# A change to a kernel

A Trainium2 kernel in raw Bass. Each change is traced through the code before it is run; then its result is given, and at the end why.

## The inputs

From the reference program:

~~~python
D_MODEL = 1024
BATCH = 1
SEQ = 512
DEPTH = 2
DEC_BATCH = 8
DEC_SEQ = 4
PAST_LEN = 4096
PAGE_SIZE = 128
N_A_LAYERS = DEPTH // 2
N_B_LAYERS = DEPTH - N_A_LAYERS
CONV_WIDTH = 31
D_FF = 4 * D_MODEL
N_HEADS = 8
QK_NOPE_DIM = 128
QK_ROPE_DIM = 64
V_HEAD_DIM = 128
Q_LORA = 768
KV_LORA = 256
ROPE_BASE = 10000.0
Q_BLOCK = 128
RMS_EPS = 1e-6
LN_EPS = 1e-5
ATTN_SCALE = (QK_NOPE_DIM + QK_ROPE_DIM) ** -0.5
kernel_name = 'yoco_conformer_conv_mla_decoder_step'
_drawn_inputs = setup_inputs
def setup_inputs(seed: int = 0) -> dict:
    key = jax.random.key(seed)
    ks = iter(jax.random.split(key, 40))
    f32 = jnp.float32
    n_pages = PAST_LEN // PAGE_SIZE
    n_used = DEC_BATCH * n_pages
    n_phys = (n_used * 5) // 4
    def nrm(shape, scale):
        return jax.random.normal(next(ks), shape, f32) * scale
    def gain(shape):
        return 1.0 + nrm(shape, 0.05)
    na, nbl = N_A_LAYERS, N_B_LAYERS
    d = D_MODEL
    page_table = jax.random.permutation(next(ks), n_phys)[:n_used].reshape(DEC_BATCH, n_pages).astype(jnp.int32)
    return {
        'x_prompt': nrm((BATCH, SEQ, d), 1.0),
        'x_sample': nrm((DEC_BATCH, DEC_SEQ, d), 1.0),
        'state_conv': nrm((na, DEC_BATCH, CONV_WIDTH - 1, d), 0.5),
        'cache_ckv': nrm((n_phys, PAGE_SIZE, KV_LORA), 1.0),
        'cache_kpe': nrm((n_phys, PAGE_SIZE, QK_ROPE_DIM), 1.0),
        'page_table': page_table,
        'g_mix': gain((DEPTH, d)),
        'g_ffn': gain((DEPTH, d)),
        'w_up': nrm((DEPTH, d, D_FF), d ** -0.5),
        'w_down': nrm((DEPTH, D_FF, d), 0.5 * D_FF ** -0.5),
        'w_pw1': nrm((na, d, 2 * d), d ** -0.5),
        'b_pw1': nrm((na, 2 * d), 0.02),
        'w_dw': nrm((na, CONV_WIDTH, d), CONV_WIDTH ** -0.5),
        'b_dw': nrm((na, d), 0.02),
        'g_cln': gain((na, d)),
        'b_cln': nrm((na, d), 0.02),
        'w_pw2': nrm((na, d, d), d ** -0.5),
        'b_pw2': nrm((na, d), 0.02),
        'g_kv_in': gain((d,)),
        'w_dkv': nrm((d, KV_LORA), d ** -0.5),
        'g_ckv': gain((KV_LORA,)),
        'w_kr': nrm((d, QK_ROPE_DIM), d ** -0.5),
        'w_uk': nrm((KV_LORA, N_HEADS, QK_NOPE_DIM), KV_LORA ** -0.5),
        'w_uv': nrm((KV_LORA, N_HEADS, V_HEAD_DIM), KV_LORA ** -0.5),
        'w_dq': nrm((nbl, d, Q_LORA), d ** -0.5),
        'g_q': gain((nbl, Q_LORA)),
        'w_uq': nrm((nbl, Q_LORA, N_HEADS * QK_NOPE_DIM), Q_LORA ** -0.5),
        'w_qr': nrm((nbl, Q_LORA, N_HEADS * QK_ROPE_DIM), Q_LORA ** -0.5),
        'w_o': nrm((nbl, N_HEADS * V_HEAD_DIM, d), (N_HEADS * V_HEAD_DIM) ** -0.5),
        'g_final': gain((d,)),
    }
def setup_inputs(seed=0):
    import zlib
    import numpy as np
    out = dict(_drawn_inputs(seed))
    spreads = {}
    factors = {'cache_ckv': 2.77,
     'cache_kpe': 5.254,
     'b_pw1': 2.716,
     'b_cln': 4.382,
     'b_pw2': 2.711,
     'g_q': 8.0}
    for name, (base, spread) in spreads.items():
        noise = np.random.default_rng([zlib.crc32(name.encode()), seed]).standard_normal(out[name].shape)
        drawn = base * np.exp(spread * noise) if base else spread * noise
        out[name] = __import__('jax').numpy.asarray(drawn.astype(out[name].dtype))
    for name, factor in factors.items():
        out[name] = (out[name] * factor).astype(out[name].dtype)
    return out
~~~

## The kernel

This version passes the check below. Parts that the changes do not touch are left out, as marked.

~~~python
from contextlib import ExitStack
import concourse.bass as bass
import numpy as np
from concourse import mybir
F32 = mybir.dt.float32
F32R = mybir.dt.float32r
I32 = mybir.dt.int32
ALU = mybir.AluOpType
ACT = mybir.ActivationFunctionType
AX = mybir.AxisListType
P = 128
D = 1024
DC = D // P
NP = 512
NB, NT = 8, 4
NS = NB * NT
T = NP + NS
HALF = T // 2
# ... lines 19 to 40 left out
NH = 8
ROPE = 64
QL, KL = 768, 256
QC, KC = QL // P, KL // P
PAST, PAGE = 4096, 128
PAGES = PAST // PAGE
RPC = 8
CK = P * RPC
# ... lines 49 to 56 stand in the diff
SK = CK // 2
NSC = NCH // 2
SPB = CPS // 2
TURNED = 2 * NH
# ... lines 61 to 66 stand in the diff
ROPE_BASE = 10000.0
VEC, at = {}, 0
for name, n in (("g_mix0", DC), ("g_ffn0", DC), ("g_kv", DC), ("g_mix1", DC), ("g_ffn1", DC), ("g_final", DC),
                ("b_pw1", 2 * DC), ("b_dw", DC), ("g_cln", DC), ("b_cln", DC), ("b_pw2", DC), ("g_ckv", KC),
                ("g_q", QC), ("w_dw", DC * TAPS)):
    VEC[name] = at
    at += n
NVEC = at
# ... lines 75 to 80 left out
    def __init__(self, eng, sem, lag=0, n=0):
        self.eng, self.sem, self.n = eng, sem, n - lag
# ... lines 83 to 86 left out
class Unit:
    def __init__(self, kind, n, nk, block=None, col=0, c=0, m=P, k0=0):
        self.kind, self.n, self.nk, self.block, self.col, self.c, self.m, self.k0 = kind, n, nk, block, col, c, m, k0
def plan():
    units, blocks = [], []
    def block(name, n, k, cols, dmas=1):
        blocks.append(dict(name=name, n=n, k=k, cols=cols, dmas=dmas, last=None))
        return len(blocks) - 1
    def pairs(kind, count, name=None, key=lambda c: c):
        for c in range(0, count, 2):
            b = block(name or kind, key(c), DC, 2 * P)
            units.extend([Unit(kind, c + j, DC, b, j * P) for j in range(2)])
    def mlp(layer):
        pairs("up", DC, f"up{layer}", lambda c: (0, c))
        for q in range(PAIRS):
            f, c = q // (DC // 2), q % (DC // 2) * 2
            g = layer * PAIRS + q
            b = block(f"up{layer}", (f + 1, c), DC, 2 * P)
            units.extend([Unit("part", g, KH, b, 0), Unit("sum", g, KH, c=1), Unit("part", g, KH, b, 0, k0=KH),
                          Unit("part", g, KH, b, P, k0=KH)] + [Unit("sum", g, KH, c=c) for c in (0, 3, 2)])
            b = block(f"down{layer}", (f, c), DC, 2 * P)
            units.extend([Unit("half", g, KH, b, j * P, k0=k0) for j in range(2) for k0 in (0, KH)])
        pairs("down", DC, f"down{layer}", lambda c: (FB - 1, c))
    for c in range(DC):
        b = block("pw1", c, DC, 2 * P)
# ... lines 112 to 115 left out
    units.append(Unit("kr", 0, DC, block("kr", 0, DC, P, 2), 0))
# ... lines 117 to 119 left out
    for n in range(NH // 2):
        units.append(Unit("qr", n, QC, block("qr", n, QC, P), 0))
        b = block("uq", 2 * n, QC, 2 * P)
# ... lines 123 to 131 left out
    for u, x in enumerate(units):
        if x.block is not None:
            blocks[x.block]["last"] = u
        wide = 1 if x.kind in ("part", "sum", "half", "uk", "uv") else 2
        place += place % wide
        x.place = place % 4
        x.after = None if held[x.place] is None else max(held[x.place:x.place + wide] + [units[u - 1].after or 0])
# ... lines 139 to 142 left out
        if x.kind not in ("part", "sum") and not (x.kind == "half" and x.k0 == 0):
# ... lines 144 to 150 left out
def decoder_program(nc, xT, hist, vecs, diags, cons, rope_tab, rows0, page_rows, page_table, cache_ckv, cache_kT, k_pages, x_keep, w_pw1, w_pw2, w_up, w_down,
                    w_dkv, w_kr, w_dq, w_uq, w_qr, w_uk, w_ukT, w_uv, w_o,
                    o_y, o_convp, o_convs, o_ckv, o_kpe):
    units, blocks = plan()
# ... lines 155 to 159 left out
    U_WO = at_u["wo", 0, 0]
    ML = [U_PW2 + DC, U_WO + DC]
    MB = [units[m].block for m in ML]
    LU = [m + DC for m in ML]
    QB = units[at_u["qr", 0, 0]].block
# ... lines 165 to 168 left out
    with ExitStack() as ctx:
        def sb(name, shape, dt=F32, to=ctx):
            return to.enter_context(nc.sbuf_tensor(name, shape, dt))
        def sem(name):
            return ctx.enter_context(nc.semaphore(name))
        turn_mem = ExitStack()
        rq = sb("rq", [P, NH // 4, 2, NP], F32R, turn_mem)
        ss = sb("ss", [P, SK], F32, turn_mem)
# ... lines 177 to 182 stand in the diff
        shift_mem.close()
        mh, ml = sb("mh", [P, DC, T], F32R), sb("ml", [P, DC, T], F32R)
        raw = sb("raw", [P, 2, DC * 2 * P])
        wh, wl = sb("wh", [P, 2, D], F32R), sb("wl", [P, 2, D], F32R)
        nat3_mem = ExitStack()
        nat3 = sb("nat3", [P, RPC * KL], F32, nat3_mem)
        nat3_mem.close()
        t0, t1 = sb("t0", [P, T]), sb("t1", [P, T])
        sq = sb("sq", [P, 2, T])
        onew_mem = ExitStack()
        onew = sb("onew", [P, 2, KL], F32, onew_mem)
        onew_mem.close()
# ... lines 195 to 197 left out
        qs = sb("qs", [P, KC + 2, NB, NS])
        eps = sb("eps", [P, 3])
        v_new = sb("v_new", [NS, KL])
        k_new = sb("k_new", [P, 3, NS])
        rows = sb("rows", [P, NB, CPS], I32)
        r0 = sb("r0", [P, CPS], I32)
        pages = sb("pages", [NB, PAGES], I32)
        tap_mem = ExitStack()
# ... lines 206 to 208 left out
        tap_mem.close()
        wuv = sb("wuv", [P, KC, NH, P])
        ps = ctx.enter_context(nc.psum_tensor("ps", [P, 8, 512], F32))
        first_half = ExitStack()
        xh = sb("xh", [P, DC, T], F32R, first_half)
        state_mem = ExitStack()
        sc, ss_ = sb("sc", [P, DC, HIST], F32, state_mem), sb("ss_", [P, DC, NB, HIST], F32, state_mem)
        state_mem.close()
        xl = sb("xl", [P, DC, T], F32R, first_half)
        mlp_mem = ExitStack()
        th, tl = sb("th", [P, KH, 4, HALF], F32R, mlp_mem), sb("tl", [P, KH, 4, HALF], F32R, mlp_mem)
        prep_mem = ExitStack()
        tt, bb = sb("tt", [P, 2, 4, HALF], F32, prep_mem), sb("bb", [P, 2, 2, T], F32, prep_mem)
        prep_mem.close()
        mh2, ml2 = sb("mh2", [P, DC, T], F32R, mlp_mem), sb("ml2", [P, DC, T], F32R, mlp_mem)
        ef = sb("ef", [P, HALF], F32, mlp_mem)
        mlp_mem.close()
        conv_mem = ExitStack()
# ... lines 227 to 233 left out
        conv_mem.close()
        att_mem = ExitStack()
        wukT, wuk = sb("wukT", [P, NH, KL], F32, att_mem), sb("wuk", [P, KC, NH, P], F32, att_mem)
# ... lines 237 to 240 left out
        vv = sb("vv", [P, 2, 2, 4, 2 * P], F32R, att_mem)
        pr = sb("pr", [P, 10 * P], F32, att_mem)
        stat = sb("stat", [P, 3, 4], F32, att_mem)
        kv_mem = ExitStack()
        kv, rk = sb("kv", [P, 3, T], F32, kv_mem), sb("rk", [P, T], F32, kv_mem)
        kv_mem.close()
        pth, ptl = sb("pth", [P, 10 * P], F32R, att_mem), sb("ptl", [P, 10 * P], F32R, att_mem)
        att_mem.close()
        first_half.close()
        smp_mem = ExitStack()
        nat0 = sb("nat0", [P, RPC * KL], F32, smp_mem)
        os_ = sb("os_", [P, KC, NH, NS], F32, smp_mem)
        sb("xh_rest", [P, DC * T - RPC * KL - KC * NH * NS], F32, smp_mem)
        nat1 = sb("nat1", [P, RPC * KL], F32, smp_mem)
        small_mem = ExitStack()
# ... lines 256 to 260 left out
        e_g = sb("e_g", [NS, SETS + 1, SPB, 2], F32, small_mem)
        e_m, e_d = sb("e_m", [NS, 3], F32, small_mem), sb("e_d", [NS, SETS + 1, SPB], F32, small_mem)
        e_w, e_t = sb("e_w", [NS, SETS + 1, SPB], F32, small_mem), sb("e_t", [NS, SETS + 1, SPB], F32, small_mem)
        small_mem.close()
        sb("xl_rest", [P, DC * T - RPC * KL], F32, smp_mem)
        nat2, nat4 = sb("nat2", [P, RPC * KL], F32, smp_mem), sb("nat4", [P, RPC * KL], F32, smp_mem)
        kp = sb("kp", [P, 2, RPC * ROPE], F32, smp_mem)
        sb("rope_rest", [P, 2 * T - 2 * RPC * ROPE], F32, smp_mem)
# ... lines 269 to 274 stand in the diff
        yo = sb("yo", [P, DC, T], F32, last_mem)
        last_mem.close()
        s_vec, s_con, s_hist, s_idx, s_att = (sem(n) for n in ("s_vec", "s_con", "s_hist", "s_idx", "s_att"))
        s_x = [sem(f"s_x{i}") for i in range(4)]
        w_in = [sem("w_in0"), sem("w_in1")]
        w_first, s_wdw = sem("w_first"), sem("s_wdw")
        w_hi, w_lo = sem("w_hi"), sem("w_lo")
        mm, freed = sem("mm"), sem("freed")
# ... lines 283 to 298 left out
        state_out = sem("state_out")
        rot, cos_out, rq_out = sem("rot"), sem("cos_out"), sem("rq_out")
        kcopy = sem("kcopy")
        vn_mm, k_hi, v_hi = sem("vn_mm"), sem("k_hi"), sem("v_hi")
        sc_mm, sc_max, pr_exp, pr_out = sem("sc_mm"), sem("sc_max"), sem("pr_exp"), sem("pr_out")
        pt_mm, pt_hi, pt_lo = sem("pt_mm"), sem("pt_hi"), sem("pt_lo")
        pv_mm, pv_hi, pv_lo = sem("pv_mm"), sem("pv_hi"), sem("pv_lo")
        qa_mm = sem("qa_mm")
# ... lines 307 to 312 stand in the diff
        s_pages = sem("s_pages")
        kt_mm, kt_act, kt_dve = sem("kt_mm"), sem("kt_act"), sem("kt_dve")
        ks_mm, ks_max, ks_exp = sem("ks_mm"), sem("ks_max"), sem("ks_exp")
        kp_mm, kp_out = sem("kp_mm"), sem("kp_out")
        ko_mm, ko_out = sem("ko_mm"), sem("ko_out")
        n_mm, n_max, n_exp, n_pt, n_out = (sem(n) for n in ("n_mm", "n_max", "n_exp", "n_pt", "n_out"))
        zeros = sem("zeros")
        e_in, e_diff, e_exp, e_fold, e_sum, e_mm, e_out = (
# ... lines 321 to 329 left out
        dve_low = (U_PW2 + 2, U_WO + 2, LD[1] + DC - 1)
# ... lines 331 to 333 left out
        PARTS = (slice(0, 2 * P), slice(2 * P, T))
        PART_BLOCKS = ((0, 1), (2, 3, 4))
        PART_ROOTS = (slice(0, 2), slice(2, 5))
# ... lines 337 to 339 left out
        SQUARES = sum(NORMS) - 2
        def last_out(i, h):
            return ps[:, bank_of(LD[1] + DC - 2 + i) + h, 0:PARTS[h].stop - PARTS[h].start]
        def last_square(i, h):
            return sq[:, (SQUARES + i) % 2, PARTS[h]]
        def mask_prompt(i):
            return con[:, CON["mask"] + 384 - P * i:CON["mask"] + 512]
        def latents(j):
            return (nat0, nat1, nat2, nat3, nat4, nat5, nat6)[NAT_SLOT[j]][:, :]
        def rotaries(j):
            m = KEY_SLOT[j]
# ... lines 351 to 357 stand in the diff
            same = [k for k in range(j) if slots[k] == slots[j]]
            return same[-1] if same else None
        def fills(slots, j):
            return sum(slots[k] == slots[j] for k in range(j + 1))
        def rotary_stack(n):
            return (xh[:, QC + n, 0:NP], xl[:, QC + n, 0:NP]) if n < 2 else (rq[:, n - 2, 0, :], rq[:, n - 2, 1, :])
        mask_new = con[:, CON["maskn"]:CON["maskn"] + 2 * NS].rearrange("p (a b) -> p a b", a=2)
        def halves(ap):
# ... lines 366 to 372 left out
        TA, TB = slice(0, HALF), slice(HALF, T)
# ... lines 374 to 380 left out
        def f32(ap):
            return ap.bitcast(F32)
# ... lines 383 to 391 left out
        blocks5 = [slice(j * P, (j + 1) * P) for j in range(4)] + [slice(T - P, T)]
# ... lines 393 to 396 left out
        def folded_at(b):
            return ps[:, 3, KL:KL + KC * NS] if b < NH // SPB - 1 else ps[:, 5, 0:KC * NS]
        def scores_at(i, par):
            return ps[:, 2 + par, (1 - par) * KL:(1 - par) * KL + SK // 2] if i < NH else ps[:, 3 + par, 0:SK // 2]
        def all_scores(i):
            flat = ps[:, :, :].rearrange("p a b -> p (a b)")
            return flat[:, 2 * 512 + KL:2 * 512 + KL + SK].rearrange("p (a b) -> p a b", a=2) if i < NH else ps[:, 3:5, 0:SK // 2]
        def probs_at(i):
            return ps[:, 2 if i < NH - 1 else 5, :]
        def values_at(i):
            return ps[:, 3, KL:2 * KL] if i < NH - 1 else ps[:, 6, 0:KL]
# ... lines 408 to 410 left out
        TGROUPS = [slice(0, 4 * P), slice(4 * P, 7 * P), slice(7 * P, 10 * P)]
# ... lines 412 to 418 left out
        def weight_raw(u):
# ... lines 420 to 424 left out
            if un.kind == "sum":
                return wsum[:, un.c, :, :]
            b = blocks[un.block]
            if b["name"] == "pw1":
                return raw[:, un.block % 2, :].rearrange("p (j c m) -> p j c m", j=2, c=DC)[:, un.col // P, :, :]
            place = raw[:, un.block % 2, 0:b["k"] * b["cols"]].rearrange("p (c m) -> p c m", c=b["k"])
            return place[:, un.k0:un.k0 + un.nk, un.col:un.col + P]
        def pair_raw(layer, q):
            n = MB[layer] + DC // 2 + 2 * q
            place = raw[:, n % 2, :].rearrange("p (c m) -> p c m", c=DC)
            return (place[:, 0:KH, 0:P], place[:, KH:DC, 0:P], place[:, 0:KH, P:2 * P], place[:, KH:DC, P:2 * P])
        PROJ = [at_u["uq", h, 0] for h in range(NH)]
# ... lines 437 to 439 left out
        block = ctx.enter_context(nc.Block())
        @block.sync
        def _(sp):
            def place_of(n):
                b = blocks[n]
                return raw[:, n % 2, 0:b["k"] * b["cols"]].rearrange("p (c m) -> p c m", c=b["k"])
            def load(n):
                b, name, i = blocks[n], blocks[n]["name"], blocks[n]["n"]
                if n >= 2:
                    sp.wait_ge(w_lo, blocks[n - 2]["last"] + 1)
                    un = units[blocks[n - 2]["last"]]
                    if un.kind == "part":
                        sp.wait_ge(w_sum_dve, 2 * un.n + 2)
                        sp.wait_ge(w_sum_pool, 2 * un.n + 2)
                if name == "pw1":
                    sp.dma_start(raw[:, n % 2, :], w_pw1[i]).then_inc(w_in[n % 2], 16)
                    return
                if name == "kr":
                    parts = [(j * ROPE, w_kr) for j in range(2)]
                elif name[:2] == "up":
                    parts = [(0, w_up[int(name[2])][:, i[0] * D + i[1] * P:i[0] * D + (i[1] + 2) * P])]
                elif name[:4] == "down":
                    parts = [(0, w_down[int(name[4])][i[0] * D:(i[0] + 1) * D, i[1] * P:(i[1] + 2) * P])]
                elif name == "dkv":
                    parts = [(0, w_dkv)]
                else:
                    w = dict(pw2=w_pw2, dq=w_dq, uq=w_uq, qr=w_qr, wo=w_o)[name]
                    parts = [(0, w[:, i * P:i * P + b["cols"]])]
                for col, w in parts:
                    sp.dma_start(place_of(n)[:, :, col:col + w.shape[1]],
                                 w.rearrange("(c p) m -> p c m", p=P)).then_inc(w_in[n % 2], 16)
            def sequence_page(n):
# ... lines 472 to 478 stand in the diff
                last = before(KEY_SLOT, j)
                if last is None:
                    sp.wait_ge(pv_mm, NH)
                else:
                    sp.wait_ge(ks_mm, last // 2 + 1)
                sp.wait_ge(k_seq[j // CPS], 16 * PAGES)
                sp.dma_start(rotaries(j), k_pages[j, :, 0, :]).then_inc(k_late[KEY_SLOT[j]], 16)
            def shift(c):
# ... lines 487 to 495 left out
            def first_block(j):
                at = slice(units[j].col * DC, (units[j].col + P) * DC)
                sp.dma_start(raw[:, 0, at], w_pw1[0, :, at]).then_inc((w_first, w_in[0])[j], 16)
# ... lines 499 to 507 left out
            load(1)
# ... lines 509 to 513 left out
            load(2)
            load(3)
            shift(0)
            for n in range(4, MB[0] + FB * DC - 2):
                if n < DC + 3:
                    shift(n - 3)
                if n == units[U_PW2].block + 3:
# ... lines 521 to 523 left out
                load(n)
# ... lines 525 to 533 left out
            load(MB[0] + FB * DC - 2)
            sp.dma_start(wuv[:, :, :, :], w_uv.rearrange("(c p) h v -> p c h v", p=P)).then_inc(s_att, 16)
            sp.dma_start(wukT[:, :, :], w_ukT).then_inc(s_att, 16)
            load(MB[0] + FB * DC - 1)
            for n in range(MB[0] + FB * DC, units[U_WO].block):
                if blocks[n]["name"] == "qr" and blocks[n]["n"] == 0:
                    sp.wait_ge(freed, units[LD[0] + DC - 1].done)
                    sp.dma_start(x_keep, x[:, :, :]).then_inc(x_kept, 16)
                    sp.wait_ge(src, FB * DC + 3)
                    sp.dma_start(o_ckv, kv[:, 0:KC, :]).then_inc(s_out, 16)
                    sp.dma_start(o_kpe, kv[0:ROPE, KC, :]).then_inc(s_out, 16)
                load(n)
                if n < QB:
                    for i in range(LATE_PAGES):
                        sequence_page(EARLY_PAGES * (MB[0] + FB * DC - DC - 5) + LATE_PAGES * (n - MB[0] - FB * DC) + i)
            last_pages = list(range(EARLY_PAGES * (MB[0] + FB * DC - DC - 5) + LATE_PAGES * (QB - MB[0] - FB * DC), NB * PAGES))
            for i in range(NH):
                if i > 0:
# ... lines 552 to 564 stand in the diff
            sp.wait_ge(e_mm, NB)
            sp.wait_ge(ko_mm, 1 + NSC)
            sp.dma_start(x[:, 3:DC, :], x_keep[:, 3:DC, :]).then_inc(x_back[1], 16)
            for n in range(units[U_WO].block + 3, len(blocks)):
                load(n)
            for h in range(2):
                for c in range(DC):
                    sp.wait_ge(y_out, h * DC + c + 1)
                    sp.dma_start(o_y[:, c, PARTS[h]], yo[:, c, PARTS[h]]).then_inc(s_out, 16)
            sp.wait_ge(s_out, 64 + 32 * DC)
        @block.gpsimd
        def _(pool):
            pf = nc.gpsimd
            def low(u):
# ... lines 579 to 583 left out
                pf.tensor_tensor(weight(wl, u), weight_raw(u), f32(weight(wh, u)), ALU.subtract).then_inc(w_lo, 1)
            def third_sum(layer, q):
# ... lines 586 to 590 left out
                pf.tensor_tensor(wsum[:, S3, :, :], a11, a21, ALU.subtract).then_inc(w_sum_pool, 1)
            def fourth_sum(layer, q):
                pool.wait_ge(w_sum_dve, 2 * (layer * PAIRS + q) + 2)
                a11, a12, a21, a22 = pair_raw(layer, q)
                pf.tensor_tensor(wsum[:, S4, :, :], a12, wsum[:, S2, :, :], ALU.subtract).then_inc(w_sum_pool, 1)
# ... lines 596 to 615 left out
            pf.memset(qs[64:128, KC, :, :], 0.0).then_inc(zeros, 1)
            pool.wait_ge(zeros, 1)
            pf.memset(qs[0:64, KC + 1, :, :], 0.0).then_inc(zeros, 1)
            pool.wait_ge(zeros, 2)
            pool.wait_ge(s_idx, 32)
            pf.tensor_scalar(rows[:, :, :], rows[:, :, :], float(ROWS), None, ALU.mult).then_inc(pool_at, 1)
            pool.wait_ge(pool_at, 1)
            for b in range(NB):
                pf.tensor_tensor(rows[:, b, :], rows[:, b, :], r0[:, :], ALU.add).then_inc(pool_at, 1)
# ... lines 625 to 627 left out
            for n in range(DC - LATER - 1, DC - 1):
                pool.wait_ge(sq_out, DC + n + 1)
                pool.wait_ge(sq_used, DC + n)
                pf.tensor_tensor(acc2[:, :], acc2[:, :], sq[:, (DC + n) % 2, :], ALU.add).then_inc(sq_used, 1)
            low(2 * DC)
            low(2 * DC + 1)
            for c in range(ML_POOL):
                pool.wait_ge(hi, DC + c + 1)
                pf.tensor_tensor(ml[:, c, :], v[:, c, :], f32(mh[:, c, :]), ALU.subtract).then_inc(lo, 1)
# ... lines 637 to 639 left out
            ck = cache_ckv.rearrange("n (s r) l -> (n s) (r l)", r=RPC)
            def gather(j):
                last = before(NAT_SLOT, j)
                if last is not None:
                    pool.wait_ge(ko_mm, 1 + last // 2 + 1)
                at = rows[:, j // CPS, j % CPS:j % CPS + 1]
                pf.indirect_dma_start(latents(j), None, ck, bass.IndirectOffsetOnAxis(ap=at, axis=0)
                                      ).then_inc(c_in[NAT_SLOT[j]], 16)
            def rotary_keys(j):
                pool.wait_ge(k_seq[j // CPS], 16 * PAGES)
# ... lines 650 to 661 stand in the diff
            pool.wait_ge(pool_at, 1 + NB)
            pool.wait_ge(mm, PROJ[NH - 1] + 1)
            gather(0)
            gather(1)
            pool.wait_ge(qa_mm, 1)
            gather(2)
            pool.wait_ge(kcopy, 2 + 4 * NH // 2)
            gather(3)
            pf.memset(e_g[:, SETS, :, 0], -BIG).then_inc(zeros, 1)
            pool.wait_ge(zeros, 3)
            pf.memset(e_g[:, SETS, :, 1], 0.0).then_inc(zeros, 1)
            pool.wait_ge(zeros, 4)
            for h in range(1, NH):
                low(UK[h])
# ... lines 676 to 683 stand in the diff
                    pool.wait_ge(w_lo, UK[NH - 1] + 1)
                    gather(TURNED)
                if h > 1:
                    gather(2 * h)
                    gather(2 * h + 1)
            pool.wait_ge(ks_mm, NH)
            rotary_keys(TURNED)
            rotary_keys(TURNED + 1)
            gather(TURNED + 1)
            gather(TURNED + 2)
            pool.wait_ge(pv_mm, NH)
            for j in range(TURNED + 3, NCH):
                gather(j)
            low(U_WO)
            low(U_WO + 1)
            for u in range(U_WO + 2, ML[1]):
                low(u)
            mlp(1)
        @block.scalar
        def _(act):
# ... lines 704 to 710 left out
            def high(u):
                un = units[u]
                if un.kind == "sum":
# ... lines 714 to 717 left out
                elif un.block is None:
# ... lines 719 to 721 left out
                else:
                    act.wait_ge(w_in[un.block % 2], blocks[un.block]["landed"])
# ... lines 724 to 726 left out
            def ahead(u):
                for n in FOLLOW.get(u, ()):
                    if not u < U_WO <= n:
# ... lines 730 to 741 left out
            def rotate(u):
                for k in range(3 if u == QR[0] else 4):
                    to, of = slice(32 * k, 32 * k + 32), slice(32 * (k ^ 1), 32 * (k ^ 1) + 32)
# ... lines 745 to 882 left out
            root_of(KL, 0, rk[:, :])
# ... lines 884 to 888 left out
            for part in (slice(0, 64), slice(64, P)):
                at = slice(0, 2) if part.start == 0 else slice(2, 4)
# ... lines 891 to 898 left out
            def rotary_split(n):
                src_()
                if n >= 2:
                    act.wait_ge(x_kept, 16)
# ... lines 903 to 905 left out
            def rotary_samples(n):
# ... lines 907 to 909 left out
                for e in range(2):
                    for half in range(2):
                        af.activation(
                            qs[64 * half:64 * half + 64, KC + half, :, NT * (2 * n + e):NT * (2 * n + e + 1)],
                            t0[64 * e:64 * e + 64, NP:T].rearrange("p (b t) -> p b t", t=NT),
                            ACT.Copy).then_inc(kcopy, 1)
            def project(h):
                act.wait_ge(mm, PROJ[h] + 1)
                split_hi(halves(mh[:, h, :]), acc_of(PROJ[h]))
# ... lines 919 to 921 left out
            def values_high(n, a):
# ... lines 923 to 925 left out
                af.activation(vv[:, n % 2, 0, 2 * a:2 * a + 2, :].rearrange("p a b -> p (a b)"),
                              ps[:, bank_of(u), :], ACT.Copy).then_inc(v_hi, 1)
            max_, pt_, pv_ = Seq(act, sc_max), Seq(act, pt_mm), Seq(act, pv_mm)
            def queries_s():
                act.wait_ge(qa_mm, 1)
                for c in range(KC):
                    af.activation(qs[:, c, :, :].rearrange("p b (h t) -> p h b t", t=NT),
                                  ps[:, 3, c * NH * NS:(c + 1) * NH * NS].rearrange("p (h b t) -> p h b t", h=NH, t=NT), ACT.Copy).then_inc(kcopy, 1)
            def keys(i, groups):
# ... lines 935 to 941 stand in the diff
                for i in (3, 2, 1, 0):
                    max_()
                    p = pr[:, POFF[i]:POFF[i] + P * (i + 1)]
                    af.activation(p, p, ACT.Exp, bias=stat[:, 0, i:i + 1], scale=-1.0,
                                  accum_out=stat[:, 1, i:i + 1]).then_inc(pr_exp, 1)
            ahead(U_DQ + QC - 1)
            keys_high(0)
            act.wait_ge(freed, units[U_DQ + QC - 1].done)
# ... lines 950 to 955 left out
            af.activation(v_new[:, :], ps[0:NS, 5, 0:KL], ACT.Copy).then_inc(kcopy, 1)
# ... lines 957 to 960 left out
            ahead(PROJ[0])
            rotary_samples(0)
            project(1)
            ahead(PROJ[1])
            for n in range(1, NH // 2):
# ... lines 966 to 968 left out
                ahead(PROJ[2 * n])
                rotary_samples(n)
                project(2 * n + 1)
                ahead(PROJ[2 * n + 1])
# ... lines 973 to 1024 left out
            for i in range(NH, NSC):
# ... lines 1026 to 1033 left out
                if i == NSC - 3:
                    high(U_WO)
                    high(U_WO + 1)
# ... lines 1037 to 1039 left out
            for c in range(DC):
                new_x(U_WO + c, xh2, "g_ffn1")
# ... lines 1042 to 1067 left out
        @block.vector
        def _(dve):
# ... lines 1070 to 1382 left out
            for part, at in ((slice(64, P), 0), (slice(0, 64), 3)):
# ... lines 1384 to 1443 left out
            def project(h):
                u = PROJ[h]
# ... lines 1446 to 1450 left out
                khi_()
                df.tensor_tensor(knl[:, :], ps[:, bank_of(UK[h]), :], f32(knh[:, :]), ALU.subtract).then_inc(freed, 1)
            def values_low(n, a):
                vhi_()
                high, low_ = (vv[:, n % 2, k, 2 * a:2 * a + 2, :].rearrange("p a b -> p (a b)") for k in range(2))
                df.tensor_tensor(low_, ps[:, bank_of(UV[n][a]), :], f32(high), ALU.subtract).then_inc(freed, 1)
            sc_, exp_, pth_, pvh_ = Seq(dve, sc_mm), Seq(dve, pr_exp), Seq(dve, pt_hi), Seq(dve, pv_hi)
            def keys(i, groups):
# ... lines 1459 to 1465 stand in the diff
                return pr[:, POFF[i]:POFF[i] + P * (i + 1)]
            def softmax():
                for i in (3, 2, 1, 0):
                    sc_()
                    df.tensor_tensor_reduce(out=prob(i), in0=ps[:, SBANK[i], 0:P * (i + 1)], in1=mask_prompt(i), scale=NSC_Q[:, i:i + 1], scalar=BIG,
                                            op0=ALU.add, op1=ALU.min, accum_out=stat[:, 0, i:i + 1]).then_inc(sc_max, 1)
            def normed():
                exp_(4)
# ... lines 1474 to 1502 left out
            def spread_weights(b):
                for s in range(SETS):
                    df.tensor_scalar(wd[NS * s:NS * (s + 1), 0:SPB], e_w[:, s, :], e_m[:, 2:3], None, ALU.mult).then_inc(e_fold, 1)
                g = slice(NS * (b % SETS), NS * (b % SETS + 1))
                df.tensor_scalar(wd[g, SPB:SPB + 1], e_w[:, SETS, 0:1], e_m[:, 2:3], None, ALU.mult).then_inc(e_fold, 1)
            def weighted_sum(b):
                g = slice(NS * (b % SETS), NS * (b % SETS + 1))
# ... lines 1510 to 1528 left out
            def cached_max(i):
                dve.wait_ge(ks_mm, i + 1)
# ... lines 1531 to 1535 left out
            def new_max():
                dve.wait_ge(n_mm, 1)
                link(df.tensor_tensor(sn[:, :, :], ps[:, 3, KL:KL + 2 * NS].rearrange("p (a b) -> p a b", a=2), mask_new, ALU.min))
# ... lines 1539 to 1573 left out
            for i in range(NH, NSC):
# ... lines 1575 to 1586 left out
            values_out(NSC - 1)
# ... lines 1588 to 1590 left out
            for c in range(DC):
                if c in (0, 3):
                    dve.wait_ge(x_back[c // 3], 16)
                new_x(U_WO + c, xl2, xh2, "g_ffn1")
# ... lines 1595 to 1625 left out
        @block.tensor
        def _(pe):
# ... lines 1628 to 1634 left out
            def product(u, ah, al, fresh=False, cols=None, norm_at=None, early_at=None, low_at=None):
# ... lines 1636 to 1638 left out
                cols = cols or [(h, slice(h * HALF, (h + 1) * HALF), HALF) for h in range(2)]
                for k in range(nk):
# ... lines 1641 to 1650 left out
                    for n, (w, a) in enumerate(((hw, ah), (hw, al), (lw, ah))):
                        for bank, part, width in cols:
# ... lines 1653 to 1655 left out
            def sums():
                nsum[0] += 1
                pe.wait_ge(sq_used, sum(NORMS[:nsum[0]]))
# ... lines 1659 to 1662 left out
            def query_sums():
                nsum[0] += 1
                pe.wait_ge(sq_used, sum(NORMS[:nsum[0]]))
# ... lines 1666 to 1729 left out
            def spread(to, a):
                for j in range(5):
                    at = slice(0, P) if j < 4 else slice(P - NS, P)
# ... lines 1733 to 1818 left out
            whole = [(0, slice(0, NP), NP)]
            def keys_product(h):
                product(UK[h], kh, kl, cols=whole)
# ... lines 1822 to 1831 left out
            def scores(h):
# ... lines 1833 to 1836 left out
                for i in (3, 2, 1, 0):
                    if i == 0 and h > 0:
                        pe.wait_ge(pv_lo, h)
                    q, n = slice(i * P, (i + 1) * P), P * (i + 1)
# ... lines 1841 to 1846 left out
                    tf.matmul(out, qr, kr[:, 2 - e, 0:n], start=False, stop=True).then_inc(sc_mm, 1)
# ... lines 1848 to 1857 left out
            def outputs(h):
                pe.wait_ge(freed, units[UV[h // 2][1]].done)
                for j in range(4):
                    if j < 3:
                        pe.wait_ge(pt_lo, 3 * h + j + 1)
                    at = slice(TOFF[j], TOFF[j] + TW[j])
                    out = ps[:, 7, j * P:NP]
                    vh, vl = (vv[:, (h // 2) % 2, k, j, (h % 2) * P:(h % 2 + 1) * P] for k in range(2))
# ... lines 1866 to 1869 left out
            def queries_s():
                pe.wait_ge(freed, units[PROJ[NH - 1]].done)
                for c in range(KC):
                    for h in reversed(range(NH)):
                        g = max(h - WIDE // NS + 1, 0)
                        m = tf.matmul(ps[:, 3, (c * NH + g) * NS:(c * NH + h + 1) * NS], wukT[:, h, c * P:(c + 1) * P],
                                      acc[:, g * NS:(h + 1) * NS], start=True, stop=True)
                m.then_inc(qa_mm, 1)
            def keys(i, groups):
# ... lines 1879 to 1889 stand in the diff
                        a = latents(j)[:, (2 * q + k // 2) * KL + (k % 2) * P:(2 * q + k // 2) * KL + (k % 2 + 1) * P]
                        m = tf.transpose(keys_at(n)[:, q * P:(q + 1) * P], a, ident)
                    m.then_inc(kt_mm, 1)
            lo_(7)
            keys_product(0)
            values_product(0, 0)
            lo_(2)
            product(QR[0], xh, xl, low_at=QC - 1)
# ... lines 1898 to 1901 left out
            product(PROJ[0], xh, xl)
            product(PROJ[1], xh, xl)
            for n in range(1, NH // 2):
                product(QR[n], xh, xl)
                product(PROJ[2 * n], xh, xl)
                product(PROJ[2 * n + 1], xh, xl)
# ... lines 1908 to 1911 left out
            def rotary_scores(i):
                b = i // SPB
                if i > 0:
                    pe.wait_ge(ks_exp, i)
                if 0 < i <= NH:
                    pe.wait_ge(kp_out, i)
                    pe.wait_ge(ko_out, i)
                if SPB < i <= NH and i % SPB == 0:
                    pe.wait_ge(e_out, (i - 1) // SPB)
                for s in range(SETS):
                    j = 2 * i + s // 2
                    if s % 2 == 0:
                        if j < TURNED + 2:
                            pe.wait_ge(k_in[KEY_SLOT[j]], 16 * fills(KEY_SLOT, j))
                        else:
                            pe.wait_ge(k_late[KEY_SLOT[j]], 16 * fills(KEY_SLOT[TURNED + 2:], j - TURNED - 2))
                    for par in range(2):
                        rows_ = slice(ROPE * par, ROPE * (par + 1))
# ... lines 1930 to 1950 stand in the diff
                            m = tf.matmul(scores_at(i, par)[NS * s:NS * (s + 1)].rearrange("p (q g s) -> p q g s", q=2, s=ROWS), qs[:, c, b, :],
                                          page_order(turned_latents(2 * i + s // 2, par, c), s), start=False, stop=(c == KC - 1))
                m.then_inc(ks_mm, 1)
            def scores_new():
                for n in range(2):
                    for c in range(3):
                        m = tf.matmul(ps[:, 3, KL + n * NS:KL + (n + 1) * NS], qs[:, c, SETS * n:SETS * (n + 1), :].rearrange("p a q -> p (a q)"),
                                      k_new[:, c, :], start=(c == 0), stop=(c == 2))
# ... lines 1959 to 1965 left out
            def values_new():
                pe.wait_ge(n_out, 1)
                for n in range(2):
                    m = tf.matmul(ps[:, 3, n * KL:(n + 1) * KL], pn[:, n, :], v_new[:, :], start=True, stop=True)
# ... lines 1970 to 1974 left out
                for c in range(KC):
                    m = tf.matmul(folded_at(b)[:, c * NS:(c + 1) * NS], oc[:, (SPB * b + 1) % SETS, c * P:(c + 1) * P], ident4[:, 0:NS], start=True, stop=True)
                m.then_inc(e_mm, 1)
            def probs_turned(i):
                pe.wait_ge(ks_exp, i + 1)
                for q in range(SETS):
                    m = tf.transpose(probs_at(i)[:, q * P:(q + 1) * P], ss[:, q * P:(q + 1) * P], ident)
                m.then_inc(kp_mm, 1)
# ... lines 1983 to 1990 stand in the diff
                        r = 2 * (2 * (s % 2) + q % 2) + q // 2
                        m = tf.matmul(values_at(i)[NS * s:NS * (s + 1)], pts[:, q, NS * s:NS * (s + 1)],
                                      latents(2 * i + s // 2)[:, r * KL:(r + 1) * KL], start=(q == 0), stop=(q == SETS - 1))
                m.then_inc(ko_mm, 1)
            def out_first(u, ks):
                if ks[0] == 0:
                    begin(u)
                hw, lw = weight(wh, u), weight(wl, u)
# ... lines 1999 to 2009 left out
            for h in range(NH):
# ... lines 2011 to 2014 left out
                turned_scores(h)
# ... lines 2016 to 2028 left out
                outputs(h)
                if h == 0:
                    values_new()
                if h > SPB and h % SPB == 1:
                    pe.wait_ge(ko_out, h + 1)
                    folded(h // SPB - 1)
                probs_turned(h)
            keys(NH, (2,))
# ... lines 2037 to 2045 stand in the diff
                    out_first(U_WO, range(3))
                if i % SPB == 1:
                    folded(i // SPB - 1)
                keys(i + 1, range(5, 7))
                if i % SPB == 1:
                    pe.wait_ge(e_out, i // SPB)
                probs_turned(i)
                keys(i + 1, (7,))
            out_first(U_WO, range(3, 6))
            values(NSC - 1)
            out_first(U_WO, range(6, DC))
            out_first(U_WO + 1, range(3))
            folded(NB - 1)
            out_first(U_WO + 1, range(3, 4))
            pe.wait_ge(e_out, NB)
            pe.wait_ge(kp_out, NSC)
# ... lines 2062 to 2067 left out
            out_first(U_WO + 1, range(4, DC))
            pe.wait_ge(s_lo, 1)
            for c in range(2):
                out_second(U_WO + c)
            for c in range(2, DC):
                product(U_WO + c, mh, ml)
# ... lines 2074 to 2089 left out
            def broadcast(h):
                pe.wait_ge(f_recip, h + 1)
                for i, j in enumerate(PART_BLOCKS[h]):
                    at = slice(0, P) if j < 4 else slice(P - NS, P)
# ... lines 2094 to 2111 left out
def kernel(x_prompt, x_sample, state_conv, cache_ckv, cache_kpe, page_table, g_mix, g_ffn, w_up, w_down,
# ... lines 2113 to 2133 left out
    rows0 = np.tile((np.arange(P) % ROWS)[:, None], (1, CPS))
    table = n(page_table)
    def turn(cache, c):
        keys = n(cache).reshape(-1, ROWS, RPC // 2, 2, c, n(cache).shape[-1] // c)
        keys = keys.transpose(0, 3, 5, 4, 2, 1) if c == 1 else keys.transpose(0, 5, 3, 4, 2, 1)
        return keys.reshape(keys.shape[0], P, -1, PAGE // 2)
# ... lines 2140 to 2146 left out
    ins = dict(
# ... lines 2148 to 2150 left out
        page_rows=np.repeat(table.reshape(NB, CPS, PPC).transpose(2, 0, 1), ROWS, 0), page_table=table,
# ... lines 2152 to 2160 left out
    at = 1 + list(ins).index("cache_kT")
    aps[at:at] = [nc.dram_tensor("k_pages", (NCH, P, PIECES, PPC * PAGE // 2), F32, kind="Internal").ap(),
# ... lines 2163 to 2167 left out
    ckv = r["o_ckv"].transpose(2, 1, 0).reshape(T, KL)
    kpe = r["o_kpe"].T
    return (y[:NP][None], y[NP:].reshape(NB, NT, D),
# ... lines 2171 to 2173 left out
            ckv[NP:].reshape(NB, NT, KL), kpe[NP:].reshape(NB, NT, ROPE))
~~~

## The check

Each version is built for the chip and then run in the instruction-level simulator with its race detector on. The run must end, and the outputs must be finite and agree with the reference within bounds. A version can fail by a data race, a semaphore race, a deadlock, NaN or inf, wrong values, a read of memory that it has not written, or a refusal by the build. The simulator fills memory that was never written with NaN and refuses most reads of bytes that still belong to an earlier tile.

## Change 1, to the kernel above

~~~diff
--- before.py
+++ after.py
@@ -49,8 +49,7 @@
 CPS = PAST // CK
 NCH = NB * CPS
 CB = 7
-ORDER = (0, 2, 4, 6, 1, 3, 5, 7)
-NG = len(ORDER)
+NG = 2 * 4
 ROWS = PAGE // RPC
 PPC = PAGES // CPS
 SETS = 4
@@ -61,6 +60,10 @@
 NAT_SLOT = [j % 4 if j < TURNED else (4, 0, 1, 5, 6, 2, 3)[(j - TURNED) % CB] for j in range(NCH)]
 KEY_SLOT = [j % 2 if j < TURNED + 2 else (2, 3, 4, 5, 6, 0, 1)[(j - TURNED - 2) % CB] for j in range(NCH)]
 PIECES = 1 + 2 * KC
+LOAD_AT = TURNED + 8
+LOADED = (NCH - 4, NCH - 3, NCH - 2, NCH - 1)
+ORDERS = {i: [g for g in (0, 2, 4, 6, 1, 3, 5, 7) if 2 * i + g // 4 not in LOADED] for i in range(NH, NSC)}
+FIRST = {i: sum(len(ORDERS[k]) for k in range(NH, i)) for i in range(NH, NSC + 1)}
 SCALE = float((P + ROPE) ** -0.5)
 BIG, MASKED = 3.0e38, 1.0e35
 RMS_EPS, LN_EPS = 1e-6, 1e-5
@@ -177,6 +180,10 @@
         pts = sb("pts", [P, SETS, P], F32, turn_mem)
         oc = sb("oc", [P, SETS, KL], F32, turn_mem)
         turn_mem.close()
+        keys_mem = ExitStack()
+        keys_x = sb("keys_x", [P, RPC * KL], F32, keys_mem)
+        early_keys = sb("early_keys", [P, RPC * KL], F32, keys_mem)
+        keys_mem.close()
         x = sb("x", [P, DC, T])
         shift_mem = ExitStack()
         shifted = sb("shifted", [P, SLOTS, GROUPS, SPAN], F32, shift_mem)
@@ -269,6 +276,7 @@
         kt = sb("kt", [P, NG, SK], F32, smp_mem)
         nat5, nat6 = sb("nat5", [P, RPC * KL], F32, smp_mem), sb("nat6", [P, RPC * KL], F32, smp_mem)
         kp2 = sb("kp2", [P, CB - 2, RPC * ROPE], F32, smp_mem)
+        keys_pr = sb("keys_pr", [P, RPC * KL], F32, smp_mem)
         smp_mem.close()
         last_mem = ExitStack()
         xh2, xl2 = sb("xh2", [P, DC, T], F32R, last_mem), sb("xl2", [P, DC, T], F32R, last_mem)
@@ -307,6 +315,7 @@
         c_in = [sem(f"c_in{i}") for i in range(CB)]
         k_in = [sem(f"k_in{i}") for i in range(CB)]
         k_late = [sem(f"k_late{i}") for i in range(CB)]
+        t_late = {j: sem(f"t_late{j}") for j in LOADED}
         t_keys = [sem(f"t_keys{i}") for i in range(2)]
         x_kept, x_back = sem("x_kept"), [sem("x_back0"), sem("x_back1")]
         k_seq = [sem(f"k_seq{b}") for b in range(NB)]
@@ -351,7 +360,15 @@
             return kp[:, m, :] if m < 2 else kp2[:, m - 2, :]
         def turned_latents(j, par, c):
             n = (2 * par + c) * PPC * PAGE // 2
-            return f32(raw[:, j % 2, n:n + PPC * PAGE // 2])
+            return turned_buffer(j)[:, n:n + PPC * PAGE // 2]
+        def turned_buffer(j):
+            if j < 2:
+                return (early_keys[:, :], f32(vv[:, 1, :, :, :].rearrange("p a b c -> p (a b c)")))[j]
+            if j < NCH - 4:
+                return f32(raw[:, j // 2 % 2 if j > TURNED else j % 2, :])
+            if j < NCH - 2:
+                return (keys_x, keys_pr)[j % 2][:, :]
+            return kt[:, 4 * (j % 2):4 * (j % 2) + 4, :].rearrange("p g c -> p (g c)")
         def page_order(keys_, s):
             return keys_.rearrange("p (g q s) -> p q g s", g=PPC, s=ROWS)[:, 2 * (s % 2):2 * (s % 2) + 2]
         def before(slots, j):
@@ -472,7 +489,7 @@
                 b, p = n // PAGES, n % PAGES
                 page = sp.value_load(pages[b:b + 1, p:p + 1], min_val=0, max_val=cache_kT.shape[0] - 1)
                 j, w = n // PPC, PAGE // 2
-                np_ = PIECES if j < TURNED else 1
+                np_ = PIECES if j < TURNED or j in LOADED else 1
                 sp.dma_start(k_pages[j, :, 0:np_, n % PPC * w:(n % PPC + 1) * w],
                              cache_kT[bass.ds(page, 1), :, 0:np_, :].rearrange("n p e c -> (n p) e c")).then_inc(k_seq[b], 16)
             def rotary_keys(j):
@@ -552,13 +569,26 @@
                     sp.wait_ge(ks_mm, i)
                 for n in last_pages[i::NH]:
                     sequence_page(n)
+            def turned_keys(j):
+                sp.dma_start(turned_buffer(j), k_pages[j, :, 1:PIECES, :].rearrange("p e c -> p (e c)")).then_inc(t_late[j], 16)
             for j in range(TURNED + 2, NCH):
-                if j == NCH - 4:
+                if j == LOAD_AT:
                     sp.wait_ge(ks_mm, NH)
-                    load(units[U_WO].block)
-                    load(units[U_WO].block + 1)
+                    for k in LOADED:
+                        if k < NCH - 4:
+                            turned_keys(k)
+                    turned_keys(NCH - 4)
+                    turned_keys(NCH - 3)
                 rotary_keys(j)
-            sp.wait_ge(sc_mm, 4 * NH)
+            for k in range(2):
+                for j in LOADED:
+                    if j < NCH - 4 and j // 2 % 2 == k:
+                        sp.wait_ge(ks_mm, j // 2 + 1)
+                load(units[U_WO].block + k)
+            sp.wait_ge(ks_mm, NSC - 2)
+            turned_keys(NCH - 2)
+            turned_keys(NCH - 1)
+            sp.wait_ge(ks_mm, NSC - 1)
             sp.dma_start(x[:, 0:3, :], x_keep[:, 0:3, :]).then_inc(x_back[0], 16)
             load(units[U_WO].block + 2)
             sp.wait_ge(e_sum, NB)
@@ -650,12 +680,18 @@
                 pf.dma_start(rotaries(j), k_pages[j, :, 0, :]).then_inc(k_in[KEY_SLOT[j]], 16)
             def turned_keys(j):
                 pool.wait_ge(k_seq[j // CPS], 16 * PAGES)
-                pf.dma_start(f32(raw[:, j % 2, :]), k_pages[j, :, 1:PIECES, :].rearrange("p e c -> p (e c)")).then_inc(t_keys[j % 2], 16)
+                pf.dma_start(turned_buffer(j), k_pages[j, :, 1:PIECES, :].rearrange("p e c -> p (e c)")).then_inc(t_keys[j % 2], 16)
             for u in range(LD[0] + DC, UK[1]):
                 low(u)
+                if u == PROJ[2]:
+                    pool.wait_ge(x_kept, 16)
+                    turned_keys(0)
+                    turned_keys(1)
             pool.wait_ge(w_lo, PROJ[NH - 1] + 1)
-            turned_keys(0)
-            turned_keys(1)
+            for k in range(2):
+                pool.wait_ge(t_keys[k], 16)
+            turned_keys(2)
+            turned_keys(3)
             pool.wait_ge(freed, units[QR[NH // 2 - 1]].done)
             rotary_keys(0)
             rotary_keys(1)
@@ -676,8 +712,9 @@
                 if (h + 1) // 2 < NH // 2:
                     low(UV[(h + 1) // 2][(h + 1) % 2])
                 pool.wait_ge(ks_mm, h)
-                turned_keys(2 * h)
-                turned_keys(2 * h + 1)
+                if h > 1:
+                    turned_keys(2 * h)
+                    turned_keys(2 * h + 1)
                 rotary_keys(2 * h)
                 rotary_keys(2 * h + 1)
                 if h == NH - 1:
@@ -935,7 +972,9 @@
                 if i >= NSC:
                     return
                 for g in groups:
-                    n = NG * (i - NH) + g
+                    if g >= len(ORDERS[i]):
+                        return
+                    n = FIRST[i] + g
                     act.wait_ge(kt_mm, n + 1)
                     af.activation(kt[:, g, :], keys_at(n), ACT.Copy).then_inc(kt_act, 1)
             def softmax():
@@ -1459,7 +1498,9 @@
                 if i >= NSC:
                     return
                 for g in groups:
-                    n = NG * (i - NH) + g
+                    if g >= len(ORDERS[i]):
+                        return
+                    n = FIRST[i] + g
                     dve.wait_ge(kt_mm, n + 1)
                     df.tensor_copy(kt[:, g, :], keys_at(n)).then_inc(kt_dve, 1)
             def prob(i):
@@ -1879,11 +1920,13 @@
                 if i >= NSC:
                     return
                 for o in groups:
-                    g = ORDER[o]
+                    if o >= len(ORDERS[i]):
+                        return
+                    g = ORDERS[i][o]
                     j, k = 2 * i + g // 4, g % 4
                     if k == 0:
                         pe.wait_ge(c_in[NAT_SLOT[j]], 16 * fills(NAT_SLOT, j))
-                    n = NG * (i - NH) + o
+                    n = FIRST[i] + o
                     if n >= 4:
                         pe.wait_ge((kt_act, kt_dve)[n % 2], (n - 4) // 2 + 1)
                     for q in range(4):
@@ -1930,21 +1973,31 @@
                         tf.matmul(scores_at(i, par)[NS * s:NS * (s + 1)].rearrange("p (q g s) -> p q g s", q=2, s=ROWS), qs[rows_, KC + par, b, :],
                                   page_order(rotaries(j)[rows_, :], s), start=True, stop=False)
             def latent_scores(i, c):
-                b = i // SPB
-                pe.wait_ge(kt_act, 4 * (i - NH) + (2, 4)[c])
-                pe.wait_ge(kt_dve, 4 * (i - NH) + (2, 4)[c])
+                b, last = i // SPB, (FIRST[i] + len(ORDERS[i]) * (c + 1) // KC) // 2
+                pe.wait_ge(kt_act, last)
+                pe.wait_ge(kt_dve, last)
+                if c == 0 and 2 * i + 1 in LOADED:
+                    pe.wait_ge(t_late[2 * i + 1], 16)
                 for par in range(2):
                     for s in range(SETS):
-                        cols = slice((s % 2) * SK // 2, (s % 2 + 1) * SK // 2)
-                        m = tf.matmul(scores_at(i, par)[NS * s:NS * (s + 1)], qs[:, c, b, :], kt[:, ORDER.index(4 * (s // 2) + 2 * par + c), cols],
-                                      start=False, stop=(c == KC - 1))
+                        j, g = 2 * i + s // 2, 4 * (s // 2) + 2 * par + c
+                        out, q = scores_at(i, par)[NS * s:NS * (s + 1)], qs[:, c, b, :]
+                        if j in LOADED:
+                            m = tf.matmul(out.rearrange("p (q g s) -> p q g s", q=2, s=ROWS), q, page_order(turned_latents(j, par, c), s),
+                                          start=False, stop=(c == KC - 1))
+                        else:
+                            cols = slice((s % 2) * SK // 2, (s % 2 + 1) * SK // 2)
+                            m = tf.matmul(out, q, kt[:, ORDERS[i].index(g), cols], start=False, stop=(c == KC - 1))
                 if c == KC - 1:
                     m.then_inc(ks_mm, 1)
             def turned_scores(i):
                 b = i // SPB
                 rotary_scores(i)
                 for k in range(2):
-                    pe.wait_ge(t_keys[k], 16 * (i + 1))
+                    if i < NH:
+                        pe.wait_ge(t_keys[k], 16 * (i + 1))
+                    else:
+                        pe.wait_ge(t_late[2 * i + k], 16)
                 for c in range(KC):
                     for par in range(2):
                         for s in range(SETS):
@@ -1983,8 +2036,8 @@
             def values(i):
                 pe.wait_ge(kp_out, i + 1)
                 pe.wait_ge(ko_out, i + 1)
-                if i < NH:
-                    for j in (2 * i, 2 * i + 1):
+                for j in (2 * i, 2 * i + 1):
+                    if j < TURNED or j in LOADED:
                         pe.wait_ge(c_in[NAT_SLOT[j]], 16 * fills(NAT_SLOT, j))
                 for q in range(SETS):
                     for s in range(SETS):
@@ -2037,9 +2090,12 @@
             pe.wait_ge(pv_lo, NH)
             keys(NH, range(3, 8))
             for i in range(NH, NSC):
-                rotary_scores(i)
-                for c in range(KC):
-                    latent_scores(i, c)
+                if len(ORDERS[i]) > 0:
+                    rotary_scores(i)
+                    for c in range(KC):
+                        latent_scores(i, c)
+                else:
+                    turned_scores(i)
                 values(i - 1)
                 keys(i + 1, range(5))
                 if i == NSC - 1:
~~~

### Trace

1. Hunks in order.
- ORDER goes; NG stays 8.
- LOAD_AT = 24, LOADED = (28..31), ORDERS and FIRST are new.
- keys_x and early_keys are laid over the memory of the closed turn_mem and of x.
- keys_pr is appended to smp_mem after kp2.
- t_late[28..31] are four new semaphores.
- turned_latents now reads turned_buffer(j): early_keys, vv[:, 1], raw, keys_x, keys_pr or kt.
- sequence_page copies all 5 pieces for j in LOADED as well.
- SP gains turned_keys(j) from k_pages; loads of the wo blocks move; the sc_mm wait becomes a ks_mm wait.
- Pool issues turned_keys(0), (1) after low(PROJ[2]), then (2), (3), and skips h = 1.
- ACT, DVE and PE keys() use ORDERS/FIRST.
- latent_scores, turned_scores and values take the loaded cases; the last PE loop calls turned_scores for i = 14, 15.

2. Constants: NCH = 32, NSC = 16, NH = 8, TURNED = 16, CPS = 4, PAGES = 32. ORDERS[8..13] have 8 entries each, ORDERS[14] and [15] none. FIRST[8] = 0, FIRST[9] = 8, FIRST[13] = 40, FIRST[14] = FIRST[15] = 48. In latent_scores, i = 8, c = 0: last = (0 + 4)//2 = 2; c = 1: 4. For i = 13: (40 + 4)//2 = 22 and 24. The former formula gave 4*5 + 2 = 22 and 24. For i = 14 keys() returns at the first g on all three engines. The counts agree.

3. Is early_keys free when Pool fills it? turn_mem holds rq 2*2*512 = 2048 words, ss 512, pts 512, oc 1024, so keys_x covers rq and early_keys covers ss, pts, oc exactly. All of it lies inside x (4352 words). Pool waits `pool.wait_ge(x_kept, 16)`, the completion of the copy of x to x_keep. low(PROJ[2]) itself follows the high half of a uq weight, whose slot needs earlier query products, which follow the norms that read x. ss is written by the exp of i = 0 and pts by the copy after it, both behind ks_mm 1, which turned_scores(0) raises after its reads. That closes for the visible writers.

4. Is vv[:, 1] overwritten before turned_scores(0) reads it? It belongs to values_high(1, a). Pool's low(UV[1][0]) comes in its h = 1 trip, UV[0][1] being in h = 0's place. The exact place of values_product(1, 0) on PE is left out; the Pool order suggests a place after turned_scores(0). Size 2*4*256 = 2048 matches.

5. t_keys counts: early (0) and (1) bring each to 16, Pool waits for 16 on both, then (2) and (3) bring 32. For h = 2, Pool waits ks_mm 2 and issues 4, 5 → 48. PE waits 16*(i + 1): 16, 32, 48, up to 128 for i = 7. Pool issues h = 2..7, so each ends at 16*8 = 128. No mixing of two in-flight DMAs on one semaphore: raw slot reuse waits for ks_mm h, which needed the previous count.

6. SP's last section, by hand. `for j in range(TURNED + 2, NCH)` starts at 18. KEY_SLOT for 18..22 is 2..6 with no earlier user, so rotary_keys waits pv_mm 8. j = 23 is slot 0, last user 16, wait ks_mm 9. rotary_keys also waits `k_seq[j // CPS]`: 18, 19 → k_seq[4]; 20..23 → k_seq[5].

7. At j == 24, before rotary_keys(24): `sp.wait_ge(ks_mm, NH)`, then `turned_keys(NCH - 4)` and `turned_keys(NCH - 3)`. keys_x overwrites rq: pv_mm 8, waited at j = 18, means outputs(7) is done, and that needs scores(7) first. So rq's last reader has finished, and removing the sc_mm wait costs nothing. keys_pr follows kp2; whether or not that is past the attention tensors, their PE readers are likewise behind pv_mm 8.

8. Source side of those two DMAs. Who writes k_pages[28, :, 1:5, :]? sequence_page(n) for n//8 = 28, that is n = 224..231, with np_ = 5 through `j in LOADED`, completing on `k_seq[b]`, b = n//32 = 7. Does turned_keys wait for it? The SP version is one line, `sp.dma_start(turned_buffer(j), k_pages[j, :, 1:PIECES, :]...).then_inc(t_late[j], 16)`, with no wait. The Pool version starts with `pool.wait_ge(k_seq[j // CPS], 16 * PAGES)`.

9. Does an earlier wait cover k_seq[7]? SP has waited only k_seq[4] and k_seq[5] by then. The first k_seq[7] wait is in rotary_keys(28), four trips later. Through ks_mm 9, PE saw rotary keys of j = 16, 17, whose Pool loads waited k_seq[4]. Pool's other k_seq waits are for j < 16. Nothing orders k_seq[7] before j = 24.

10. Does the shared SP queue order the copy and the read? Both are issued by SP, the page copies first. The Trainium skill's DMA page says two DMAs through the same engine or queue are not ordered: a DMA that reads bytes an earlier one writes can see stale data, and the first one's completion semaphore must be waited for. The time between (from the trip after ks_mm 7 at the latest to ks_mm 9) makes landing likely, but it is not an ordering. The same gap holds for j = 29. So DRAM k_pages[28] and [29] have a write and a read that nothing orders.

11. j = 30, 31: they are issued after rotary_keys(31), so k_seq[7] has been waited. They overwrite kt after ks_mm 14, i.e. latent_scores(13) done; no copies into kt remain after n = 47. Ordered. x[:, 0:3] is reloaded after ks_mm 15, when turned_scores(14) has read keys_x. Ordered.

12. Deadlock question: ACT's high(U_WO) at i = 13 needs wo loads that SP issues after rotary_keys(31), slot 1, last user 24, ks_mm 13. That is i = 12's scores, whose kt copies precede on ACT. No cycle. c_in waits in values for j in 28..31 replace the ones keys() held; latent counts 0..13 keep theirs. keys_pr adds 8 KiB per partition to smp_mem; the total cannot be formed from the printed lines.

13. Weighing: reuse of SBUF, counts and the chain of waits hold on the visible lines. The unguarded read of k_pages[28] and [29] at j = 24 is missing its k_seq[7] wait on every schedule. The values would likely be right by timing, so the race detector should meet it first, as a data race in DRAM.

Verdict before the run: it fails with a data race (chance of passing: 10 in 100).

### Result

The version failed with a data race.

~~~text
RaceCondition: Single-core race (core 0)
READ(k_pages) without proper synchronization with prior op WRITE(k_pages) that updates k_seq7 to 48, but this READ only waited on k_seq7 >= 32. Both are SDMA packets (numbered per (queue, engine) ring, over the whole run, in the order their producers registered them): prior is packets on HWDGE queue of SP (qSPDynamicHW) engines 0,1,2,3,4,5,6,7,8,9,10,11,12,13,14,15 (#433 on engine 0); current is packets on HWDGE queue of SP (qSPDynamicHW) engines 0,1,2,3,4,5,6,7,8,9,10,11,12,13,14,15 (#469 on engine 0): the two DMAs spray these bytes over their engines differently (or the simulator does not kn [cut]
Prior Instruction I-3533 :  SP DMACopy out=[dt.float32@k_pages_set+9175168:[[512, 640], [1, 64]], R64[SP_bcreg0_lo:SP_bcreg0_hi]] in=[dt.float32@cache_kT_set:R[SP_tmp_3531][[64, 640], [1, 64]], R64[SP_bcreg0_lo:SP_bcreg0_hi]] queue=qSPDynamicHW mode=Copy oob_is_err=True cce_op=AluOpType.bypass single_packet=False ant_dge_precooked=False  update:S[k_seq7]+=16
Current Instruction I-3966 :  SP DMACopy wait:S[ks_mm]>=8 out=[dt.float32@keys_x_set:[[2048, 128], [1, 2048]]] in=[dt.float32@k_pages_set+9175552:[[2560, 128], [1, 2048]]] queue=qSPDynamicHW mode=Copy oob_is_err=True cce_op=AluOpType.bypass single_packet=False ant_dge_precooked=True  update:S[t_late28]+=16
~~~

## Trying a fix

Steps 8 to 10 found it. WRITE I-3533 is the page copy that raises `k_seq7` to 48; READ I-3966 is `turned_keys(28)` into `keys_x`, with `t_late28`, covered only to 32. The repair supplies the full 16 * PAGES wait, as Pool's version has, inside SP's `turned_keys`, serving every LOADED chunk.

~~~diff
--- before.py
+++ after.py
@@ -571,4 +571,5 @@
                     sequence_page(n)
             def turned_keys(j):
+                sp.wait_ge(k_seq[j // CPS], 16 * PAGES)
                 sp.dma_start(turned_buffer(j), k_pages[j, :, 1:PIECES, :].rearrange("p e c -> p (e c)")).then_inc(t_late[j], 16)
             for j in range(TURNED + 2, NCH):
~~~

The 32 page copies of sequence 7 each add 16, so `k_seq[7]` reaches exactly 512. All are issued before the loop over `j`, so the wait can end and adds no cycle. It orders the reads of chunks 28 to 31 after every page write. No space or semaphore is added. What remains is a hidden second fault in the late buffers `keys_x`, `keys_pr` and `kt`, whose reuse looks ordered on the printed lines. Chance of passing: 87 in 100.

The patched version passed the check.

The pass confirms that the missing wait was the only fault the check met; the patched version was not run on a chip. The patch cures it: `turned_keys` now waits for all 32 page copies of sequence 7. It gives up the chance for the reads of 28 and 29 to start before those copies land. SP issues in order, so the same wait also holds back `rotary_keys(24)` to `rotary_keys(27)`, which themselves need only `k_seq[6]`. For 30 and 31 the wait repeats what `rotary_keys(28)` already made SP wait for.

## Why change 1 failed

The rule is in the Trainium skill's DMA page: a DMA that reads what an earlier one writes needs that one's completion semaphore, even on the same queue. Before the change, pieces 1 and up of `k_pages` were filled by SP only for j < TURNED, and read by Pool's `turned_keys` behind its `k_seq` wait; later chunks used piece 0, which `rotary_keys` guards. By the skill a chip could read stale keys; not run.

The trace in hindsight. The verdict before the run was right. Steps 8 to 10 decided it and hold. Step 3 speaks of visible writers, but the writers of `ss` and `pts` stand in left-out lines; so do those of `oc`, which `early_keys` also covers and whose writers the step does not discuss. Step 4 rested on left-out lines and said so. Step 7 left open whether keys_pr lies "past the attention tensors"; its remark on their readers and step 12's ACT order also rested on left-out lines, without saying so. The first run names a pair in slab 28; 29 had the same missing wait, and the patched version, which guards both, passed. Step 9's "Nothing orders" is right for the full count, though the message credits the read with 32, a count that no printed line before it waits for.

To carry over. When a DMA that reads bytes written by other DMAs is added, or moves to another engine or earlier in its queue, check that its issue point comes after a wait, its own or one it follows through other waits, for the full completion count of the DMAs that write them; issuing both from one queue is no substitute.
